# A change to a kernel

A Trainium2 kernel in Tile for eight cores. Each change is traced through the code before it is run; then its result is given, and at the end why.

## The inputs

From the reference program:

~~~python
D_MODEL = 1024
BATCH = 1
SEQ = 1024
DEPTH = 2
CHUNK = 64
ROPE_THETA = 10000.0
NORM_EPS = 1e-6
M_HEADS = 4
M_DQK = 64
M_DV = 128
CONV_K = 4
S_QHEADS = 8
S_KVHEADS = 2
S_HD = 64
S_WINDOW = 128
C_HEADS = 8
C_Q_LORA = 384
C_KV_LORA = 256
C_NOPE = 128
C_ROPE = 64
C_DV = 128
Q_BLOCK = 128
M_QK_W = M_HEADS * M_DQK
M_V_W = M_HEADS * M_DV
S_Q_W = S_QHEADS * S_HD
S_KV_W = S_KVHEADS * S_HD
MIX_EVEN = M_V_W + S_Q_W
MIX_ODD = C_HEADS * C_DV
EVEN_WIDTHS = (M_QK_W, M_QK_W, M_V_W, M_V_W, 2 * M_HEADS, S_Q_W, S_KV_W, S_KV_W, MIX_EVEN)
E_IN = sum(EVEN_WIDTHS)
ODD_WIDTHS = (C_Q_LORA, C_KV_LORA, C_ROPE, MIX_ODD)
O_IN = sum(ODD_WIDTHS)
N_EVEN = (DEPTH + 1) // 2
N_ODD = DEPTH // 2
kernel_name = "hybrid_mlstm_swa_mla_stream"
_drawn_inputs = setup_float32
def setup_float32(seed: int = 0) -> dict:
    key = jax.random.key(0)
    ks = jax.random.split(key, 20)
    nrm = jax.random.normal
    D = D_MODEL
    f_bias = 3.0 + 0.5 * nrm(ks[6], (N_EVEN, M_HEADS))
    i_bias = 0.1 * nrm(ks[7], (N_EVEN, M_HEADS))
    return {
        'x': nrm(ks[0], (BATCH, SEQ, D)),
        'c': nrm(ks[1], (BATCH, D)),
        'ada_w': nrm(ks[2], (DEPTH, D, 3 * D)) * D ** -0.5,
        'ada_b': 0.02 * nrm(ks[3], (DEPTH, 3 * D)),
        'norm_g': 1.0 + 0.1 * nrm(ks[4], (DEPTH, D)),
        'e_w_in': nrm(ks[5], (N_EVEN, D, E_IN)) * D ** -0.5,
        'e_conv_w': nrm(ks[8], (N_EVEN, CONV_K, 2 * M_QK_W)) * CONV_K ** -0.5,
        'e_gate_b': jnp.concatenate([i_bias, f_bias], axis=-1),
        'e_head_g': 1.0 + 0.1 * nrm(ks[9], (N_EVEN, M_V_W)),
        'e_sinks': 0.5 * nrm(ks[10], (N_EVEN, S_QHEADS)),
        'e_w_out': nrm(ks[11], (N_EVEN, MIX_EVEN, D)) * MIX_EVEN ** -0.5,
        'o_w_in': nrm(ks[12], (N_ODD, D, O_IN)) * D ** -0.5,
        'o_q_g': 1.0 + 0.1 * nrm(ks[13], (N_ODD, C_Q_LORA)),
        'o_kv_g': 1.0 + 0.1 * nrm(ks[14], (N_ODD, C_KV_LORA)),
        'o_w_uq': nrm(ks[15], (N_ODD, C_Q_LORA, C_HEADS * (C_NOPE + C_ROPE))) * C_Q_LORA ** -0.5,
        'o_w_ukv': nrm(ks[16], (N_ODD, C_KV_LORA, C_HEADS * (C_NOPE + C_DV))) * C_KV_LORA ** -0.5,
        'o_w_out': nrm(ks[17], (N_ODD, MIX_ODD, D)) * MIX_ODD ** -0.5,
        'final_g': 1.0 + 0.1 * nrm(ks[18], (D,)),
    }
def setup_float32(seed=0):
    import zlib
    import numpy as np
    out = dict(_drawn_inputs(seed))
    spreads = {}
    factors = {'ada_b': 2.777, 'e_head_g': 2.852, 'e_sinks': 8.0, 'o_q_g': 8.0}
    for name, (base, spread) in spreads.items():
        noise = np.random.default_rng([zlib.crc32(name.encode()), seed]).standard_normal(out[name].shape)
        drawn = base * np.exp(spread * noise) if base else spread * noise
        out[name] = __import__('jax').numpy.asarray(drawn.astype(out[name].dtype))
    for name, factor in factors.items():
        out[name] = (out[name] * factor).astype(out[name].dtype)
    return out
def setup_inputs():
    return {k: jnp.asarray(v).astype(jnp.bfloat16) for k, v in setup_float32(0).items()}
~~~

## The kernel

This version passes the check below. Parts that the changes do not touch are left out, as marked.

~~~python
import numpy as np
import ml_dtypes
import concourse.bass as bass
from concourse import mybir
from concourse.kernels.custom_comms.mesh import tile_mesh_allgather_device, tile_mesh_alltoall_device
BF = mybir.dt.bfloat16
F32 = mybir.dt.float32
ALU = mybir.AluOpType
ACT = mybir.ActivationFunctionType
AX = mybir.AxisListType
GROUPS = [list(range(8))]
EPS = 1e-6
ALL = ("core_a", "core_b", "hbm")
def input_shard_spec():
    return {
        "x": (None, ALL, None),
        "ada_w": (None, None, ALL),
        "ada_b": (None, ALL),
        "e_sinks": (None, ALL),
        "o_w_uq": (None, None, ALL),
        "o_w_ukv": (None, None, ALL),
    }
def _const_table():
    ident = np.eye(128)
    rot = np.zeros((128, 128))
    for g in range(2):
        for i in range(32):
            rot[64 * g + 32 + i, 64 * g + i] = -1.0
            rot[64 * g + i, 64 * g + 32 + i] = 1.0
    swa = np.zeros((128, 192))
    swa[0:64, 128:192] = -1e30
    swa[64:128, 0:64] = -1e30
    swa0 = swa.copy()
    swa0[:, 0:64] = -1e30
    s = np.arange(128)
    mls = np.where(s[:, None] > s[None, :], 1e30, 0.0)
    mls4 = np.tile(mls, (1, 4))
    att = np.zeros((128, 128))
    att[0:64, 64:128] = -1e30
    tri = np.where(s[:, None] <= s[None, :], 1.0, 0.0)
    shift = np.zeros((128, 128))
    for i in range(64):
        shift[i, 64 + i] = 1.0
    t = np.concatenate([ident, tri, rot, swa, swa0, mls4, att, shift], axis=1)
    return t.astype(ml_dtypes.bfloat16)
def _rope_table():
    inv = 1.0 / (10000.0 ** (np.arange(0, 64, 2, dtype=np.float32) / 64))
    ang = np.arange(1024, dtype=np.float32)[None, :] * inv[:, None]
    cos = np.tile(np.cos(ang), (4, 1))
    sin = np.tile(np.sin(ang), (4, 1))
    return np.concatenate([cos, sin], axis=1).astype(ml_dtypes.bfloat16)
def kernel(tc, ins, outs):
    nc = tc.nc
    out = outs[0]
    V, S, T, G = nc.vector, nc.scalar, nc.tensor, nc.gpsimd
    ctab = nc.inline_tensor(_const_table(), "ctab")
    rtab = nc.inline_tensor(_rope_table(), "rtab")
    with (
        tc.sbuf_pool(name="sb", bufs=1) as sb,
        tc.sbuf_pool(name="wk", bufs=2) as wk,
        tc.psum_pool(name="psa", bufs=4) as psa,
        tc.psum_pool(name="pst", bufs=2) as pst,
        tc.psum_pool(name="psf", bufs=1) as psf,
        tc.psum_pool(name="pss", bufs=1) as pss,
    ):
        def big(name="a"):
            return psa.tile([128, 512], F32, name=name, tag="a")
        def tpt(name="tp"):
            return pst.tile([128, 8, 128], BF, name=name, tag="tp")
        def fill(name="f"):
            return psf.tile([128, 512], F32, name=name, tag="f")
        smb = pss.tile([128, 512], F32, name="smb")
        SMC = {"pm0": 0, "pm1": 4, "bqk": 8, "pgt": 16, "pb": 32, "pbl": 40, "pul": 48, "pmp": 56, "pbc": 64, "prc": 80, "pr1": 88, "m1": 128, "m2": 264}
        def small(shape, name, tag=None):
            c = SMC[tag or name]
            n = int(np.prod(shape[1:]))
            v = smb[0:shape[0], c:c + n]
            return v.rearrange("p (a b) -> p a b", b=shape[2]) if len(shape) == 3 else v
        warm = sb.tile([128, 2], F32, name="warm")
        V.memset(warm[:], 0.0)
        S.activation(warm[:, 1:2], warm[:, 0:1], ACT.Tanh)
        xr = sb.tile([128, 1024], BF, name="xr")
        nc.sync.dma_start(out=xr[:], in_=ins["x"][0])
        rows = sb.tile([39, 128], BF, name="rows")
        S.dma_start(out=rows[0:8, :], in_=ins["c"][0].rearrange("(k p) -> k p", p=128))
        S.dma_start(out=rows[24:30, :], in_=ins["ada_b"][:, :].rearrange("l (k p) -> (l k) p", p=128))
        idt = sb.tile([128, 256], BF, name="idt")
        nc.sync.dma_start(out=idt[:], in_=ctab[:, 0:256])
        adat = sb.tile([128, 2, 8, 384], BF, name="adat", tag="ada")
        ada = [adat[:, l] for l in range(2)]
        adr = [ins["ada_w"][l].rearrange("(k p) f -> p k f", p=128) for l in range(2)]
        nc.sync.dma_start(out=ada[0], in_=adr[0])
        S.dma_start(out=rows[8:24, :], in_=ins["norm_g"][:, :].rearrange("l (k p) -> (l k) p", p=128))
        pid = nc.sync.partition_id()
        hm = pid // 2
        kvh = pid // 4
        ew = ins["e_w_in"][0].rearrange("(k p) f -> p k f", p=128)
        wrs = sb.tile([128, 2, 8, 386], BF, name="wrs", tag="wrs")
        wr = wrs[:, 0]
        ws = wrs[:, 1]
        GC, VM, VS, QK, SQ = slice(0, 2), slice(2, 66), slice(66, 130), slice(130, 258), slice(258, 386)
        def wload(c0, n, off):
            return nc.sync.dma_start(out=wr[:, :, c0:c0 + n], in_=ew[:, :, bass.ds(off, n)])
        S.dma_start(out=rows[30:33, :], in_=ins["o_q_g"][0].rearrange("(k p) -> k p", p=128))
        S.dma_start(out=rows[33:35, :], in_=ins["o_kv_g"][0].rearrange("(k p) -> k p", p=128))
        wload(0, 1, hm + 1536)
        wload(1, 1, hm + 1540)
        wload(130, 64, hm * 64)
        wload(194, 64, hm * 64 + 256)
        gb = sb.tile([128, 2], BF, name="gb")
        nc.sync.dma_start(out=gb[:, 0:1], in_=ins["e_gate_b"][0:1, bass.ds(hm, 1)].partition_broadcast(128))
        nc.sync.dma_start(out=gb[:, 1:2], in_=ins["e_gate_b"][0:1, bass.ds(hm + 4, 1)].partition_broadcast(128))
        nc.sync.dma_start(out=rows[35:39, 0:64], in_=ins["e_conv_w"][0][:, bass.ds(hm * 64, 64)])
        nc.sync.dma_start(out=rows[35:39, 64:128], in_=ins["e_conv_w"][0][:, bass.ds(hm * 64 + 256, 64)])
        bg = []
        def later(eng, **kw):
            bg.append(eng.dma_start(**kw))
        bg.append(wload(2, 64, pid * 64 + 512))
        bg.append(wload(258, 64, pid * 64 + 1544))
        bg.append(wload(322, 64, kvh * 64 + 2056))
        bg.append(wload(66, 64, kvh * 64 + 2184))
        ct = sb.tile([128, 1280], BF, name="ct")
        later(nc.sync, out=ct[:], in_=ctab[:, 256:1536])
        rt = sb.tile([128, 2, 1024], BF, name="rt")
        later(nc.sync, out=rt[:], in_=rtab[:, :].rearrange("p (a f) -> p a f", a=2))
        sk = sb.tile([128, 1], BF, name="sk")
        later(nc.sync, out=sk[:], in_=ins["e_sinks"][0:1, 0:1].partition_broadcast(128))
        later(nc.sync, out=ada[1], in_=adr[1])
        wo = sb.tile([128, 8, 512], BF, name="wo", tag="wo")
        wz = sb.tile([128, 8, 1024], BF, name="wz", tag="wz")
        later(nc.sync, out=wo[:], in_=ew[:, :, 1024:1536])
        hg = sb.tile([128, 512], BF, name="hg")
        later(nc.sync, out=hg[:], in_=ins["e_head_g"][0:1, :].partition_broadcast(128))
        for h in range(2):
            later(nc.sync, out=wz[:, 4 * h:4 * h + 4, :], in_=ew[:, 4 * h:4 * h + 4, 2312:3336])
        wout0 = sb.tile([128, 8, 1024], BF, name="wout0", tag="wout0")
        eo = ins["e_w_out"][0].rearrange("(k p) f -> p k f", p=128)
        for h in range(2):
            later(nc.sync, out=wout0[:, 4 * h:4 * h + 4, :], in_=eo[:, 4 * h:4 * h + 4, :])
        woi = sb.tile([128, 8, 704], BF, name="woi")
        oi = ins["o_w_in"][0].rearrange("(k p) f -> p k f", p=128)
        for h in range(2):
            later(nc.sync, out=woi[:, 4 * h:4 * h + 4, :], in_=oi[:, 4 * h:4 * h + 4, 0:704])
        wuq = sb.tile([128, 3, 192], BF, name="wuq")
        later(nc.sync, out=wuq[:], in_=ins["o_w_uq"][0].rearrange("(k p) f -> p k f", p=128))
        wukv = sb.tile([128, 2, 256], BF, name="wukv")
        later(nc.sync, out=wukv[:], in_=ins["o_w_ukv"][0].rearrange("(k p) f -> p k f", p=128))
        fg = sb.tile([128, 1024], BF, name="fg")
        later(nc.sync, out=fg[:], in_=ins["final_g"][:].unsqueeze(0).partition_broadcast(128))
        ident = idt[:, 0:128]
        rot = ct[:, 0:128]
        mswa = ct[:, 128:320]
# ... lines 153 to 156 left out
        onesf = sb.tile([128, 128], F32, name="onesf")
        G.memset(onesf[:], 1.0)
        nhalf = sb.tile([128, 4], F32, name="nhalf")
        G.memset(nhalf[:], -0.5)
        onesb = sb.tile([128, 128], BF, name="onesb")
        G.memset(onesb[:], 1.0)
        sel = sb.tile([96, 8, 128], BF, name="sel", tag="t_sel")
        G.memset(sel[:], 0.0)
        Rs = sb.tile([96, 128], BF, name="Rs")
        G.memset(Rs[:], 0.0)
        def rpow(r, n=1):
            G.tensor_tensor(r, r, nhalf[:, 0:n], ALU.pow)
        acc0 = sb.tile([128, 2], F32, name="acc0")
        junk0 = wk.tile([128, 1024], BF, name="junk0", tag="junk")
        S.activation(junk0[:, 0:512], xr[:, 0:512], ACT.Square, scale=1024 ** -0.5, accum_out=acc0[:, 0:1])
        V.tensor_tensor_reduce(junk0[:, 512:1024], xr[:, 512:1024], xr[:, 512:1024], 1.0 / 1024, 0.0, ALU.mult, ALU.add, acc0[:, 1:2])
        r0 = sb.tile([128, 1], F32, name="r0")
        V.tensor_scalar(r0[:], acc0[:, 0:1], acc0[:, 1:2], EPS, ALU.add, ALU.add)
        rpow(r0[:])
        xn = sb.tile([128, 1024], BF, name="xn", tag="t_xn")
        V.tensor_scalar(xn[:, 0:512], xr[:, 0:512], r0[:, 0:1], None, ALU.mult)
        V.tensor_scalar(xn[:, 512:1024], xr[:, 512:1024], r0[:, 0:1], None, ALU.mult)
        xnT = sb.tile([128, 8, 128], BF, name="xnT", tag="t_xnT")
        tp = tpt()
        for k in range(4):
            T.transpose(tp[:, k, :], xn[:, k * 128:(k + 1) * 128], ident)
        V.tensor_copy(xnT[:, 0:4, :], tp[:, 0:4, :])
        tp = tpt()
        for k in range(4, 8):
            T.transpose(tp[:, k, :], xn[:, k * 128:(k + 1) * 128], ident)
        S.copy(xnT[:, 4:8, :], tp[:, 4:8, :])
        smt = sb.tile([128, 40], F32, name="smt")
        tsm = pst.tile([128, 40], BF, name="tsm", tag="tp")
        T.transpose(tsm[:, 0:8], rows[0:8, :], ident[0:8, 0:8])
        V.tensor_copy(smt[:, 0:8], tsm[:, 0:8])
        th = sb.tile([128, 8], F32, name="th")
        S.activation(th[:], smt[:, 0:8], ACT.Tanh, scale=0.5)
        cs0 = sb.tile([128, 8], F32, name="cs0")
        V.scalar_tensor_tensor(cs0[:], th[:], 1.0, smt[:, 0:8], ALU.add, ALU.mult)
        csil = sb.tile([128, 8], BF, name="csil")
        V.tensor_scalar(csil[:], cs0[:], 0.5, None, ALU.mult)
        mods = [sb.tile([128, 8, 3], F32, name=f"mod{l}") for l in range(2)]
        mod_own = sb.tile([128, 6], F32, name="mod_own")
        def gemv(l):
            pm = small([128, 3], f"pm{l}")
            for j in range(3):
                for k in range(8):
                    T.matmul(pm[:, j:j + 1], ada[l][:, k, j * 128:(j + 1) * 128], csil[:, k:k + 1], start=(k == 0), stop=(k == 7))
            V.tensor_tensor(mod_own[:, 3 * l:3 * l + 3], pm[:], smt[:, 24 + 3 * l:27 + 3 * l], ALU.add)
        tsm1 = pst.tile([128, 40], BF, name="tsm1", tag="tp")
        T.transpose(tsm1[:, 0:30], rows[0:30, :], ident[0:30, 0:30])
        V.tensor_copy(smt[:, 8:30], tsm1[:, 8:30])
        gemv(0)
        def mod_a(l):
            mm = mods[l][:].rearrange("p r j -> p (r j)")
            a = sb.tile([128, 8], F32, name=f"a{l}")
            V.scalar_tensor_tensor(a[:], mm[:, 8:16], 1.0, smt[:, 8 + 8 * l:16 + 8 * l], ALU.add, ALU.mult)
            shb = sb.tile([128, 8], BF, name=f"shb{l}")
            V.tensor_copy(shb[:], mm[:, 0:8])
            return a, mm[:, 0:8], mm[:, 16:24], shb
        recs = sb.tile([128, 2, 8, 4, 128], BF, name="recs", tag="recs")
        rec = [recs[:, h] for h in range(2)]
        with tc.collective(replica_groups=GROUPS, shared_outs=[recs[:], mods[0][:]], sems=3) as cc:
            def xsend(h):
                cc.remote_dma_broadcast_einops(rec[h].rearrange("p r k f -> p r (k f)"), xnT[:, 4 * h:4 * h + 4, :].rearrange("p k f -> p (k f)"), remote_sem=cc.sems[h], repeat="R p f -> S p R f")
            xsend(0)
            cc.remote_dma_broadcast_einops(mods[0][:], mod_own[:, 0:3], remote_sem=cc.sems[2], repeat="R p f -> S p R f")
            xsend(1)
            xtrig = cc.last_trigger
            cc.wait_inc(cc.sems[2], 16, acquire=[mods[0][:]])
            cc.wait_inc(cc.sems[0], 16, acquire=[recs[:, 0]])
            cc.wait_inc(cc.sems[1], 16, acquire=[recs[:, 1]])
        for d in bg:
            tc.add_manual_dep(d.ins, xtrig.ins.name, mybir.DependencyInfo(mybir.DependencyClass.Sync, mybir.DependencyReason.DATA), reason="gather first")
        a0, sh0, g0, shb0 = mod_a(0)
        for k in range(8):
            V.tensor_scalar(ws[:, k, QK], wr[:, k, QK], a0[:, k:k + 1], None, ALU.mult)
            S.activation(ws[:, k, GC], wr[:, k, GC], ACT.Copy, scale=a0[:, k:k + 1])
        for k in range(8):
            if k % 2:
# ... lines 237 to 239 left out
        for k in range(8):
            V.tensor_scalar(ws[:, k, 2:130], wr[:, k, 2:130], a0[:, k:k + 1], None, ALU.mult)
        bqk = small([128, 2], "bqk")
        for k in range(8):
            T.matmul(bqk[:, 0:1], wr[:, k, QK], shb0[:, k:k + 1], start=(k == 0), stop=(k == 7))
        for k in range(8):
            T.matmul(bqk[:, 1:2], wr[:, k, SQ], shb0[:, k:k + 1], start=(k == 0), stop=(k == 7))
        bcols = sb.tile([128, 2], F32, name="bcols")
        V.tensor_copy(bcols[:], bqk[:])
        prow = small([128, 130], "prow", "m1")
        for k in range(8):
            T.matmul(prow[:, 0:2], shb0[:, k:k + 1].to_broadcast([128, 128]), wr[:, k, 0:2], start=(k == 0), stop=(k == 7))
        for k in range(8):
            T.matmul(prow[:, 2:130], shb0[:, k:k + 1].to_broadcast([128, 128]), wr[:, k, 2:130], start=(k == 0), stop=(k == 7))
        brow = sb.tile([128, 130], F32, name="brow")
        gbf = sb.tile([128, 2], F32, name="gbf")
        V.tensor_tensor(gbf[:], prow[:, 0:2], gb[:], ALU.add)
        V.tensor_copy(brow[:, 2:130], prow[:, 2:130])
        tsm2 = pst.tile([128, 40], BF, name="tsm2", tag="tp")
        T.transpose(tsm2[:, 0:39], rows[0:39, :], ident[0:39, 0:39])
        V.tensor_copy(smt[:, 30:39], tsm2[:, 30:39])
        diag = sb.tile([128, 4, 128], BF, name="diag")
        for j in range(4):
            V.tensor_scalar(diag[:, j, :], ident, smt[:, 35 + j:36 + j], None, ALU.mult)
        identf = sb.tile([128, 128], F32, name="identf")
        G.tensor_copy(identf[:], ident)
        trif = sb.tile([128, 128], F32, name="trif")
        G.tensor_copy(trif[:], idt[:, 128:256])
        for g in range(3):
            G.tensor_copy(sel[32 * g:32 * g + 8], ident[32 * g:32 * g + 8, 32 * g:32 * g + 8].unsqueeze(2).to_broadcast([8, 8, 128]))
        def xblk(k, b):
            return rec[k // 4][:, b, k % 4, :]
        def xhalf(k, h):
            return rec[k // 4][:, 4 * h:4 * h + 4, k % 4, :]
        pgt = small([128, 8, 2], "pgt")
        for b in range(8):
            for k in range(8):
                T.matmul(pgt[:, b, :], xblk(k, b), ws[:, k, GC], start=(k == 0), stop=(k == 7))
        li = sb.tile([128, 8], F32, name="li")
        fp = sb.tile([128, 8], F32, name="fp")
        V.tensor_scalar(fp[:], pgt[:, :, 1], gbf[:, 1:2], None, ALU.add)
        V.tensor_scalar(li[:], pgt[:, :, 0], gbf[:, 0:1], None, ALU.add)
        af = sb.tile([128, 8], F32, name="af")
# ... lines 283 to 285 left out
        lf = sb.tile([128, 8], F32, name="lf")
        V.scalar_tensor_tensor(lf[:], fp[:], 0.0, af[:], ALU.min, ALU.subtract)
        xq = sb.tile([128, 1028], BF, name="xq", tag="t_xq")
        G.memset(xq[:, 0:4], 0.0)
        pqk = [big("pqk") for h in range(2)]
        for h in range(2):
            for k in range(8):
                T.matmul(pqk[h][:].rearrange("p (r f) -> p r f", r=4), ws[:, k, QK], xhalf(k, h), start=(k == 0), stop=(k == 7))
            S.activation(xq[:, 4 + h * 512:4 + (h + 1) * 512], pqk[h][:], ACT.Identity, bias=bcols[:, 0:1])
        pb = small([128, 8], "pb")
        T.matmul(pb[:], trif[:], lf[:], start=True, stop=True)
        pbl = small([1, 8], "pbl")
        T.matmul(pbl[:], onesf[:, 0:1], lf[:], start=True, stop=True)
        u = sb.tile([128, 8], F32, name="u")
        V.tensor_tensor(u[:], li[:], pb[:], ALU.subtract)
        bcol = sb.tile([128, 8], F32, name="bcol")
        V.tensor_copy(bcol[:], pb[:])
        blr = sb.tile([1, 8], F32, name="blr")
        V.tensor_copy(blr[:], pbl[:])
        pu = small([8, 128], "pu", "m1")
        T.transpose(pu[:], u[:], identf[:])
        U = sb.tile([8, 128], F32, name="U")
        uT = sb.tile([8, 128], F32, name="uT")
        V.tensor_copy(uT[:], pu[:])
        V.tensor_tensor_scan(U[:], uT[:], uT[:], -3e38, ALU.max, ALU.max)
        pul = small([1, 8], "pul")
        T.matmul(pul[:], U[:, 127:128], identf[0:8, 0:8], start=True, stop=True)
        mrow = sb.tile([1, 9], F32, name="mrow")
        V.memset(mrow[:, 0:1], 0.0)
# ... lines 315 to 317 left out
        row2 = sb.tile([1, 16], F32, name="row2")
# ... lines 319 to 322 left out
        R = sb.tile([8, 128], F32, name="R")
        mp = sb.tile([8, 1], F32, name="mp")
# ... lines 325 to 327 left out
        R1 = sb.tile([8, 128], F32, name="R1")
# ... lines 329 to 331 left out
        prc = small([128, 8], "prc")
        T.transpose(prc[:], R[:], identf[0:8, 0:8])
        bc = sb.tile([128, 16], F32, name="bc")
        V.tensor_copy(bc[:], pbc[:])
        ex = sb.tile([128, 4, 8], F32, name="ex")
# ... lines 337 to 342 left out
        qT = sb.tile([64, 1024], BF, name="qT", tag="t_qT")
        kT = sb.tile([64, 1024], BF, name="kT", tag="t_kT")
        for h in range(2):
# ... lines 346 to 348 left out
            tq = wk.tile([128, 512], BF, name="tq", tag="tq")
# ... lines 350 to 353 left out
        for j in range(8):
            T.transpose(tpk[:, j, 0:64], kT[:, j * 128:(j + 1) * 128], ident[0:64, 0:64])
        krow = sb.tile([128, 8, 64], BF, name="krow")
        S.copy(krow[:], tpk[:, :, 0:64])
        def rope(src_fn, outa, outb, name, bias):
            for h in range(2):
                ps = big(name + "x")
                src_fn(ps, h)
                xs = wk.tile([128, 512], BF, name=name + "xs", tag="rxs")
# ... lines 363 to 366 left out
                t1 = wk.tile([128, 512], BF, name=name + "t1", tag="rt1")
                t2 = wk.tile([128, 512], BF, name=name + "t2", tag="rt2")
# ... lines 369 to 375 left out
        qs = sb.tile([64, 1024], BF, name="qs", tag="t_qs")
        ks = sb.tile([64, 1088], BF, name="ks", tag="t_ks")
        G.memset(ks[:, 0:64], 0.0)
        def sproj(ps, h):
            for k in range(8):
                T.matmul(ps[:].rearrange("p (r f) -> p r f", r=4), ws[:, k, SQ], xhalf(k, h), start=(k == 0), stop=(k == 7))
        rope(sproj, qs[:], ks[:, 64:1088], "rs", bcols[:, 1:2])
        vm1 = sb.tile([128, 8, 65], BF, name="vm1")
        G.memset(vm1[:, :, 64:65], 1.0)
        vs = sb.tile([128, 8, 64], BF, name="vs")
# ... lines 386 to 393 left out
        snd = sb.tile([128, 8, 130], BF, name="snd")
        skf = sb.tile([128, 1], F32, name="skf")
        V.tensor_copy(skf[:], sk[:])
        mx = sb.tile([128, 8], F32, name="mx")
        nmx = sb.tile([128, 8], F32, name="nmx")
        rs = sb.tile([128, 8], F32, name="rs")
        est = sb.tile([128, 8], F32, name="est")
        Ps = sb.tile([128, 8, 192], BF, name="Ps", tag="t_Ps")
# ... lines 402 to 418 left out
        D = sb.tile([128, 8, 128], BF, name="D", tag="t_D")
        PT = sb.tile([128, 8, 128], BF, name="PT", tag="t_PT")
        vw = sb.tile([128, 8, 65], BF, name="vw", tag="t_vw")
# ... lines 422 to 434 left out
        PsT = sb.tile([128, 8, 256], BF, name="PsT", tag="t_PsT")
# ... lines 436 to 446 left out
        for b in range(8):
            T.matmul(pov[:, b, :], PsT[:, b, 128:256], vs[:, b, :], start=True, stop=(b == 0))
            if b:
                T.matmul(pov[:, b, :], PsT[64:128, b, 0:128], vs[64:128, b - 1, :], start=False, stop=True)
        V.tensor_tensor(snd[:, :, 64:128], pov, rs[:].unsqueeze(2).to_broadcast([128, 8, 64]), ALU.mult)
        pc = big("pC")
        pcv = pc[0:64, 0:455].rearrange("p (j f) -> p j f", j=7)
        for j in range(7):
            T.matmul(pcv[:, j, :], krow[:, j, :], vw[:, j, :], start=True, stop=True)
        Cf = sb.tile([64, 8, 65], F32, name="Cf", tag="t_snd_")
# ... lines 457 to 459 left out
        Cb = sb.tile([64, 8, 65], BF, name="Cb")
        S.activation(Cb[:, 0:4, :], Cf[:, 0:4, :], ACT.Copy, scale=1.0 / 32)
        S.activation(Cb[:, 4:8, :], Cf[:, 4:8, :], ACT.Copy, scale=1.0 / 32)
        num = sb.tile([128, 8, 65], F32, name="num", tag="t_num")
        hq = sb.tile([128, 8, 64], F32, name="hq", tag="t_hq")
        ssv = sb.tile([128, 8], F32, name="ssv")
        for h in range(2):
# ... lines 467 to 474 left out
            hs = slice(4 * h, 4 * h + 4)
            V.tensor_tensor(num[:, hs, :], piv, w_inter[:, hs].unsqueeze(2).to_broadcast([128, 4, 65]), ALU.mult)
            V.tensor_tensor(num[:, hs, :], num[:, hs, :], pnv, ALU.add)
            S.activation(hq[:, hs, :], num[:, hs, 0:64], ACT.Square)
        dd = sb.tile([128, 8], F32, name="dd")
        V.scalar_tensor_tensor(dd[:], num[:, :, 64], -1.0, num[:, :, 64], ALU.mult, ALU.max)
        V.tensor_tensor(dd[:], dd[:], e_negm, ALU.max)
        V.reciprocal(dd[:], dd[:])
        V.tensor_tensor(snd[:, :, 0:64], num[:, :, 0:64], dd[:].unsqueeze(2).to_broadcast([128, 8, 64]), ALU.mult)
        V.tensor_reduce(ssv[:], hq[:], AX.X, ALU.add)
        V.tensor_tensor(ssv[:], ssv[:], dd[:], ALU.mult)
# ... lines 486 to 488 left out
        gemv(1)
        tile_mesh_allgather_device(tc, mods[1][:], mod_own[:, 3:6], "R p f -> S p R f", replica_groups=GROUPS)
        woiz = sb.tile([128, 8, 1024], BF, name="woiz", tag="recs")
        wout1 = sb.tile([128, 8, 1024], BF, name="wout1", tag="ada")
        oo = ins["o_w_out"][0].rearrange("(k p) f -> p k f", p=128)
        for h in range(2):
            later(nc.sync, out=wout1[:, 4 * h:4 * h + 4, :], in_=oo[:, 4 * h:4 * h + 4, :])
        for h in range(2):
            nc.sync.dma_start(out=woiz[:, 4 * h:4 * h + 4, :], in_=oi[:, 4 * h:4 * h + 4, 704:1728])
        hTo = sb.tile([128, 8, 128], BF, name="hTo", tag="t_hTo")
        for k in range(8):
# ... lines 500 to 503 left out
        def zo(w, c0):
            ps = fill("pz")
            for k in range(8):
                T.matmul(ps[:], hTo[:, k, :], w[:, k, c0:c0 + 512], start=(k == 0), stop=(k == 7))
            t = wk.tile([128, 512], BF, name="tz", tag="tz")
            S.activation(t[:], ps[:], ACT.Tanh, scale=0.5)
            return ps, t
        Gm = sb.tile([128, 512], BF, name="Gm")
        Gs = sb.tile([128, 512], BF, name="Gs")
        _, t = zo(wo, 0)
        g1 = sb.tile([128, 512], BF, name="g1")
        V.scalar_tensor_tensor(g1[:], t[:], 1.0, hg[:], ALU.add, ALU.mult)
        ps, t = zo(wz, 0)
        g2 = sb.tile([128, 512], BF, name="g2")
# ... lines 518 to 521 left out
        xT = sb.tile([128, 8, 128], BF, name="xT")
        xtp = psf.tile([128, 8, 128], BF, name="xtp", tag="f")
        for k in range(8):
            T.transpose(xtp[:, k, :], xr[:, k * 128:(k + 1) * 128], ident)
        S.copy(xT[:], xtp[:])
        a1, sh1, g1c, shb1 = mod_a(1)
        woia = sb.tile([128, 8, 704], BF, name="woia", tag="wrs")
# ... lines 529 to 533 left out
        shw = sb.tile([128, 704], F32, name="shw")
        for c0, n in ((0, 384), (384, 320)):
            ps = fill("psh")
            for k in range(8):
                T.matmul(ps[:, 0:n], shb1[:, k:k + 1].to_broadcast([128, 128]), woi[:, k, c0:c0 + n], start=(k == 0), stop=(k == 7))
            S.copy(shw[:, c0:c0 + n], ps[:, 0:n])
        wuqg = sb.tile([128, 3, 256], BF, name="wuqg")
        G.memset(wuqg[:], 0.0)
        for k in range(3):
            V.tensor_scalar(wuqg[:, k, 0:192], wuq[:, k, :], smt[:, 30 + k:31 + k], None, ALU.mult)
        wukvg = sb.tile([128, 2, 256], BF, name="wukvg")
        for k in range(2):
            V.tensor_scalar(wukvg[:, k, :], wukv[:, k, :], smt[:, 33 + k:34 + k], None, ALU.mult)
        gb1 = sb.tile([128, 1024], BF, name="gb1")
        for h in range(2):
            ps = fill("pg")
            for k in range(4):
                dg = wk.tile([128, 128], BF, name="dg", tag="dg")
                V.tensor_scalar(dg[:], ident, g1c[:, 4 * h + k:4 * h + k + 1], None, ALU.mult)
                T.matmul(ps[:, k * 128:(k + 1) * 128], onesb[:], dg[:], start=True, stop=True)
            S.copy(gb1[:, h * 512:(h + 1) * 512], ps[:])
        rcv = sb.tile([128, 8, 130], BF, name="rcv")
        tile_mesh_alltoall_device(tc, rcv[:], snd[:], replica_groups=GROUPS)
        rst = sb.tile([128, 4], F32, name="rst")
        V.tensor_reduce(rst[:], rcv[:, :, 128:130].rearrange("p (h t) e -> p h t e", t=2), AX.XY, ALU.add)
        V.tensor_scalar(rst[:], rst[:], 16.0 / 128, 16 * EPS, ALU.mult, ALU.add)
        rpow(rst[:], 4)
        y = sb.tile([128, 1024], BF, name="y", tag="t_y")
        y2 = wk.tile([128, 8, 64], BF, name="y2", tag="tq")
        V.tensor_tensor(y[:, 512:1024].rearrange("p (r f) -> p r f", r=8), rcv[:, :, 64:128], Gs[:].rearrange("p (r f) -> p r f", r=8), ALU.mult)
        V.tensor_tensor(y2[:], rcv[:, :, 0:64], Gm[:].rearrange("p (r f) -> p r f", r=8), ALU.mult)
        V.tensor_tensor(y[:, 0:512].rearrange("p (h f) -> p h f", h=4), y2[:].rearrange("p (h t) f -> p h (t f)", t=2), rst[:].unsqueeze(2).to_broadcast([128, 4, 128]), ALU.mult)
        yT = sb.tile([128, 8, 128], BF, name="yT", tag="t_yT")
        for ks_, eng in ((range(4, 8), S.copy), (range(4), V.tensor_copy)):
            tp = tpt("tpy")
            for k in ks_:
                T.transpose(tp[:, k, :], y[:, k * 128:(k + 1) * 128], ident)
            eng(yT[:, ks_[0]:ks_[0] + 4, :], tp[:, ks_[0]:ks_[0] + 4, :])
        x1T = sb.tile([128, 8, 128], F32, name="x1T", tag="t_PsT")
        x1b = sb.tile([128, 8, 128], BF, name="x1b", tag="t_hn")
        sqb = sb.tile([128, 8, 128], BF, name="sqb", tag="t_hq")
        for h in range(2):
            ps = big("pw")
            for j in range(4):
                d = 4 * h + j
                for k in (4, 5, 6, 7, 0, 1, 2, 3):
                    T.matmul(ps[:, j * 128:(j + 1) * 128], wout0[:, k, d * 128:(d + 1) * 128], yT[:, k, :], start=(k == 4), stop=(k == 3))
                V.scalar_tensor_tensor(x1T[:, d, :], ps[:, j * 128:(j + 1) * 128], g0[:, d:d + 1], xT[:, d, :], ALU.mult, ALU.add)
                S.copy(x1b[:, d, :], x1T[:, d, :])
# ... lines 583 to 591 left out
        r1 = sb.tile([128, 1], F32, name="r1")
        V.tensor_scalar(r1[:], pr1[:], 1.0 / 1024, EPS, ALU.mult, ALU.add)
        rpow(r1[:])
        lf32 = sb.tile([128, 704], F32, name="lf32", tag="t_Ps")
        V.scalar_tensor_tensor(lf32[:, 384:704], pl2[:, 0:320], r1[:, 0:1], shw[:, 384:704], ALU.mult, ALU.add)
        V.scalar_tensor_tensor(lf32[:, 0:384], pl1[:, 0:384], r1[:, 0:1], shw[:, 0:384], ALU.mult, ALU.add)
        acq = sb.tile([128, 2], F32, name="acq")
        junk = wk.tile([128, 1024], BF, name="junk", tag="junk")
# ... lines 600 to 603 left out
        lat = sb.tile([128, 768], BF, name="lat", tag="t_xq")
# ... lines 605 to 608 left out
        latT = sb.tile([128, 6, 128], BF, name="latT", tag="t_num")
        cT = sb.tile([128, 2, 8, 3, 128], BF, name="cT", tag="wz")
        for h in (1, 0):
            tp = tpt("tpl")
            for k in range(3):
                T.transpose(tp[:, k, :], lat[:, (3 * h + k) * 128:(3 * h + k + 1) * 128], ident)
            [V.tensor_copy, S.copy][h](latT[:, 3 * h:3 * h + 3, :], tp[:, 0:3, :])
        with tc.collective(replica_groups=GROUPS, shared_outs=[cT[:]], sems=2) as cc:
            for h in (1, 0):
                cc.remote_dma_broadcast_einops(cT[:, h].rearrange("p r k f -> p r (k f)"), latT[:, 3 * h:3 * h + 3, :].rearrange("p k f -> p (k f)"), remote_sem=cc.sems[h], repeat="R p f -> S p R f")
            for h in (1, 0):
                cc.wait_inc(cc.sems[h], 16, acquire=[cT[:, h]])
        def cq(k, s):
            return cT[:, 0, s, k, :]
        def ckv(k, s):
            return cT[:, 1, s, k, :]
        kn = sb.tile([128, 1024], BF, name="kn", tag="t_xnT")
        qn = sb.tile([128, 1024], BF, name="qn", tag="t_xn")
        vv = sb.tile([128, 8, 128], BF, name="vv", tag="t_D")
# ... lines 628 to 638 left out
        qr = sb.tile([64, 1024], BF, name="qr", tag="t_qT")
        kr = sb.tile([64, 1024], BF, name="kr", tag="t_kT")
        def lproj(ps, h):
            pv = ps[:].rearrange("p (r f) -> p r f", r=4)
            T.matmul(pv, shf[0:64, :], cT[0:64, 1, 4 * h:4 * h + 4, 2, :], start=True, stop=False)
            for k in range(3):
                T.matmul(pv, wuqg[:, k, 128:256], cq(k, slice(4 * h, 4 * h + 4)), start=False, stop=(k == 2))
        rope(lproj, qr[:], kr[:], "rl", None)
        for h in range(2):
            ps = big("pqn")
            for k in range(3):
                T.matmul(ps[:].rearrange("p (r f) -> p r f", r=4), wuqg[:, k, 0:128], cq(k, slice(4 * h, 4 * h + 4)), start=(k == 0), stop=(k == 2))
            S.copy(qn[:, h * 512:(h + 1) * 512], ps[:])
        dr1 = sb.tile([128, 128], F32, name="dr1")
        V.tensor_scalar(dr1[:], ident, r1[:, 0:1], None, ALU.mult)
        pr1b = fill("pr1b")
        T.matmul(pr1b[:, 0:128], onesf[:], dr1[:], start=True, stop=True)
        r1b = sb.tile([128, 128], F32, name="r1b")
        S.copy(r1b[:], pr1b[:, 0:128])
        h1T = sb.tile([128, 8, 128], BF, name="h1T", tag="t_y")
        for k in range(8):
            hw = wk.tile([128, 128], F32, name="hw", tag="hw")
            V.scalar_tensor_tensor(hw[:], x1T[:, k, :], a1[:, k:k + 1], r1b[:], ALU.mult, ALU.mult)
            S.activation(h1T[:, k, :], hw[:], ACT.Identity, bias=sh1[:, k:k + 1])
        x1 = sb.tile([128, 1024], F32, name="x1", tag="wo")
        for h in range(2):
            ps = fill("px1")
            for j in range(4):
                T.transpose(ps[:, j * 128:(j + 1) * 128], x1T[:, 4 * h + j, :], identf[:])
            S.copy(x1[:, h * 512:(h + 1) * 512], ps[:])
        zg = sb.tile([128, 8, 128], BF, name="zg", tag="t_hTo")
        for h in range(2):
            ps = fill("pz1")
            for c in range(4):
                for k in range(8):
                    T.matmul(ps[:, c * 128:(c + 1) * 128], woiz[:, k, (4 * h + c) * 128:(4 * h + c + 1) * 128], h1T[:, k, :], start=(k == 0), stop=(k == 7))
            t = wk.tile([128, 512], BF, name="tz1", tag="tz")
            S.activation(t[:], ps[:], ACT.Tanh, scale=0.5)
            V.scalar_tensor_tensor(zg[:, 4 * h:4 * h + 4, :].rearrange("p c f -> p (c f)"), t[:], 1.0, ps[:], ALU.add, ALU.mult)
        SC = 192.0 ** -0.5
        snd2 = sb.tile([128, 8, 128], BF, name="snd2", tag="t_PT")
        Pns = {}
        def scores(i):
            nk = (i + 1) * 128
            qb = slice(i * 128, (i + 1) * 128)
            banks = []
            for c0 in range(0, nk, 512):
# ... lines 686 to 690 left out
                if last:
                    T.matmul(ps[:, w - 128:w], ident, matt, start=False, stop=True)
                banks.append((ps, c0, w))
            mxa = wk.tile([128, 2], F32, name="mxa", tag="mxa")
            for n, (ps, c0, w) in enumerate(banks):
                V.tensor_reduce(mxa[:, n:n + 1], ps[:, 0:w], AX.X, ALU.max)
            nm = wk.tile([128, 1], F32, name="nm", tag="nm")
# ... lines 698 to 701 left out
            P = wk.tile([128, 1024], BF, name="P", tag="junk")
            sums = wk.tile([128, 2], F32, name="sums", tag="sums")
            for n, (ps, c0, w) in enumerate(banks):
                S.activation(P[:, c0:c0 + w], ps[:, 0:w], ACT.Exp, scale=SC, bias=nm[:, 0:1], accum_out=sums[:, n:n + 1])
            rv = wk.tile([128, 1], F32, name="rv", tag="rv")
# ... lines 707 to 711 left out
            Pn = wk.tile([128, 1024], BF, name="Pn", tag="Pn")
            V.tensor_scalar(Pn[:, 0:nk], P[:, 0:nk], rv[:, 0:1], None, ALU.mult)
            Pns[i] = Pn
        def values(i):
            Pn = Pns[i]
            tp = tpt("tpP")
            for j in range(i + 1):
                T.transpose(tp[:, j, :], Pn[:, j * 128:(j + 1) * 128], ident)
            PT2 = wk.tile([128, 8, 128], BF, name="PT2", tag="PT2")
            hh = (2 * (i + 1) + 2) // 3
# ... lines 722 to 727 left out
            S.copy(snd2[:, i, :], po[:])
        order = [7, 6, 5, 4, 3, 2, 1, 0]
        for n, i in enumerate(order):
            scores(i)
            if n:
                values(order[n - 1])
        values(order[-1])
        rcv2 = sb.tile([128, 8, 128], BF, name="rcv2", tag="t_qs")
        tile_mesh_alltoall_device(tc, rcv2[:], snd2[:], replica_groups=GROUPS)
        y1T = sb.tile([128, 8, 128], BF, name="y1T", tag="t_ks")
        for h in range(2):
            V.tensor_tensor(y1T[:, 4 * h:4 * h + 4, :], rcv2[:, 4 * h:4 * h + 4, :], zg[:, 4 * h:4 * h + 4, :], ALU.mult)
        x2 = sb.tile([128, 1024], F32, name="x2", tag="t_sel")
        acc2 = sb.tile([128, 2], F32, name="acc2")
        for h in range(2):
# ... lines 743 to 745 left out
            t = wk.tile([128, 512], F32, name="tw", tag="Pn")
            V.tensor_tensor(t[:], ps[:], gb1[:, h * 512:(h + 1) * 512], ALU.mult)
            V.tensor_tensor(x2[:, h * 512:(h + 1) * 512], t[:], x1[:, h * 512:(h + 1) * 512], ALU.add)
            junk = wk.tile([128, 1024], BF, name="junk2", tag="junk")
            S.activation(junk[:, 0:512], x2[:, h * 512:(h + 1) * 512], ACT.Square, scale=1024 ** -0.5, accum_out=acc2[:, h:h + 1])
        r2 = sb.tile([128, 1], F32, name="r2")
        V.tensor_scalar(r2[:], acc2[:, 0:1], acc2[:, 1:2], EPS, ALU.add, ALU.add)
        rpow(r2[:])
        fin = sb.tile([128, 2, 512], BF, name="fin", tag="t_yT")
        ov = out[0].rearrange("(r p) (h f) -> p r h f", p=128, h=2)
        for h in range(2):
            V.scalar_tensor_tensor(fin[:, h, :], x2[:, h * 512:(h + 1) * 512], r2[:, 0:1], fg[:, h * 512:(h + 1) * 512], ALU.mult, ALU.mult)
            fa = sb.tile([128, 8, 512], BF, name=f"fa{h}", tag=["recs", "wout0"][h])
            tile_mesh_allgather_device(tc, fa[:], fin[:, h, :], "R p f -> S p R f", replica_groups=GROUPS)
            nc.sync.dma_start(out=ov[:, :, h, :], in_=fa[:])
~~~

## The check

Each version is built for the chip and then run in the instruction-level simulator with its race detector on. The run must end, and the outputs must be finite and agree with the reference within bounds. A version can fail by a data race, a semaphore race, a deadlock, NaN or inf, wrong values, a read of memory that it has not written, or a refusal by the build. The simulator fills memory that was never written with NaN and refuses most reads of bytes that still belong to an earlier tile. Tile gives a tile its slot at its first write; tiles of one tag take their slots in the order in which the code first writes them, while other ready work may be reordered; a deadlock over slots is found when the kernel is built.

## Change 1, to the kernel above

~~~diff
--- before.py
+++ after.py
@@ -1,6 +1,8 @@
 import numpy as np
 import ml_dtypes
 import concourse.bass as bass
+from concourse.libnrt import PhysicalAddress, get_dma_mask_from_physical, logical_to_physical_core_id
+from concourse.kernels.custom_comms.operand import DstId, remote_transfer
 from concourse import mybir
 from concourse.kernels.custom_comms.mesh import tile_mesh_allgather_device, tile_mesh_alltoall_device
 BF = mybir.dt.bfloat16
@@ -43,6 +45,12 @@
         shift[i, 64 + i] = 1.0
     t = np.concatenate([ident, tri, rot, swa, swa0, mls4, att, shift], axis=1)
     return t.astype(ml_dtypes.bfloat16)
+def _sel_table():
+    t = np.zeros((96, 8, 128))
+    for g in range(3):
+        for j in range(8):
+            t[32 * g + j, j, :] = 1.0
+    return t.reshape(96, 1024).astype(ml_dtypes.bfloat16)
 def _rope_table():
     inv = 1.0 / (10000.0 ** (np.arange(0, 64, 2, dtype=np.float32) / 64))
     ang = np.arange(1024, dtype=np.float32)[None, :] * inv[:, None]
@@ -54,6 +62,7 @@
     out = outs[0]
     V, S, T, G = nc.vector, nc.scalar, nc.tensor, nc.gpsimd
     ctab = nc.inline_tensor(_const_table(), "ctab")
+    stab = nc.inline_tensor(_sel_table(), "stab")
     rtab = nc.inline_tensor(_rope_table(), "rtab")
     with (
         tc.sbuf_pool(name="sb", bufs=1) as sb,
@@ -101,24 +110,26 @@
         GC, VM, VS, QK, SQ = slice(0, 2), slice(2, 66), slice(66, 130), slice(130, 258), slice(258, 386)
         def wload(c0, n, off):
             return nc.sync.dma_start(out=wr[:, :, c0:c0 + n], in_=ew[:, :, bass.ds(off, n)])
-        S.dma_start(out=rows[30:33, :], in_=ins["o_q_g"][0].rearrange("(k p) -> k p", p=128))
-        S.dma_start(out=rows[33:35, :], in_=ins["o_kv_g"][0].rearrange("(k p) -> k p", p=128))
         wload(0, 1, hm + 1536)
         wload(1, 1, hm + 1540)
         wload(130, 64, hm * 64)
         wload(194, 64, hm * 64 + 256)
-        gb = sb.tile([128, 2], BF, name="gb")
-        nc.sync.dma_start(out=gb[:, 0:1], in_=ins["e_gate_b"][0:1, bass.ds(hm, 1)].partition_broadcast(128))
-        nc.sync.dma_start(out=gb[:, 1:2], in_=ins["e_gate_b"][0:1, bass.ds(hm + 4, 1)].partition_broadcast(128))
-        nc.sync.dma_start(out=rows[35:39, 0:64], in_=ins["e_conv_w"][0][:, bass.ds(hm * 64, 64)])
-        nc.sync.dma_start(out=rows[35:39, 64:128], in_=ins["e_conv_w"][0][:, bass.ds(hm * 64 + 256, 64)])
         bg = []
         def later(eng, **kw):
             bg.append(eng.dma_start(**kw))
+        gb = sb.tile([128, 2], BF, name="gb")
+        later(nc.sync, out=gb[:, 0:1], in_=ins["e_gate_b"][0:1, bass.ds(hm, 1)].partition_broadcast(128))
+        later(nc.sync, out=gb[:, 1:2], in_=ins["e_gate_b"][0:1, bass.ds(hm + 4, 1)].partition_broadcast(128))
+        later(nc.sync, out=rows[35:39, 0:64], in_=ins["e_conv_w"][0][:, bass.ds(hm * 64, 64)])
+        later(nc.sync, out=rows[35:39, 64:128], in_=ins["e_conv_w"][0][:, bass.ds(hm * 64 + 256, 64)])
         bg.append(wload(2, 64, pid * 64 + 512))
         bg.append(wload(258, 64, pid * 64 + 1544))
         bg.append(wload(322, 64, kvh * 64 + 2056))
         bg.append(wload(66, 64, kvh * 64 + 2184))
+        sel = sb.tile([96, 8, 128], BF, name="sel", tag="t_sel")
+        later(nc.sync, out=sel[:].rearrange("p a f -> p (a f)"), in_=stab[:, :])
+        later(nc.sync, out=rows[30:33, :], in_=ins["o_q_g"][0].rearrange("(k p) -> k p", p=128))
+        later(nc.sync, out=rows[33:35, :], in_=ins["o_kv_g"][0].rearrange("(k p) -> k p", p=128))
         ct = sb.tile([128, 1280], BF, name="ct")
         later(nc.sync, out=ct[:], in_=ctab[:, 256:1536])
         rt = sb.tile([128, 2, 1024], BF, name="rt")
@@ -160,8 +171,6 @@
         G.memset(nhalf[:], -0.5)
         onesb = sb.tile([128, 128], BF, name="onesb")
         G.memset(onesb[:], 1.0)
-        sel = sb.tile([96, 8, 128], BF, name="sel", tag="t_sel")
-        G.memset(sel[:], 0.0)
         Rs = sb.tile([96, 128], BF, name="Rs")
         G.memset(Rs[:], 0.0)
         def rpow(r, n=1):
@@ -226,8 +235,10 @@
             cc.wait_inc(cc.sems[2], 16, acquire=[mods[0][:]])
             cc.wait_inc(cc.sems[0], 16, acquire=[recs[:, 0]])
             cc.wait_inc(cc.sems[1], 16, acquire=[recs[:, 1]])
+        def after(inst, first):
+            tc.add_manual_dep(inst.ins, first.ins.name, mybir.DependencyInfo(mybir.DependencyClass.Sync, mybir.DependencyReason.DATA), reason="order")
         for d in bg:
-            tc.add_manual_dep(d.ins, xtrig.ins.name, mybir.DependencyInfo(mybir.DependencyClass.Sync, mybir.DependencyReason.DATA), reason="gather first")
+            after(d, xtrig)
         a0, sh0, g0, shb0 = mod_a(0)
         for k in range(8):
             V.tensor_scalar(ws[:, k, QK], wr[:, k, QK], a0[:, k:k + 1], None, ALU.mult)
@@ -245,7 +256,7 @@
         for k in range(8):
             T.matmul(bqk[:, 1:2], wr[:, k, SQ], shb0[:, k:k + 1], start=(k == 0), stop=(k == 7))
         bcols = sb.tile([128, 2], F32, name="bcols")
-        V.tensor_copy(bcols[:], bqk[:])
+        abias = V.tensor_copy(bcols[:], bqk[:])
         prow = small([128, 130], "prow", "m1")
         for k in range(8):
             T.matmul(prow[:, 0:2], shb0[:, k:k + 1].to_broadcast([128, 128]), wr[:, k, 0:2], start=(k == 0), stop=(k == 7))
@@ -255,22 +266,21 @@
         gbf = sb.tile([128, 2], F32, name="gbf")
         V.tensor_tensor(gbf[:], prow[:, 0:2], gb[:], ALU.add)
         V.tensor_copy(brow[:, 2:130], prow[:, 2:130])
+        identf = sb.tile([128, 128], F32, name="identf")
+        G.tensor_copy(identf[:], ident)
+        trif = sb.tile([128, 128], F32, name="trif")
+        G.tensor_copy(trif[:], idt[:, 128:256])
+        def xblk(k, b):
+            return rec[k // 4][:, b, k % 4, :]
+        def xhalf(k, h):
+            return rec[k // 4][:, 4 * h:4 * h + 4, k % 4, :]
         tsm2 = pst.tile([128, 40], BF, name="tsm2", tag="tp")
-        T.transpose(tsm2[:, 0:39], rows[0:39, :], ident[0:39, 0:39])
+        tr2 = T.transpose(tsm2[:, 0:39], rows[0:39, :], ident[0:39, 0:39])
         V.tensor_copy(smt[:, 30:39], tsm2[:, 30:39])
         diag = sb.tile([128, 4, 128], BF, name="diag")
         for j in range(4):
             V.tensor_scalar(diag[:, j, :], ident, smt[:, 35 + j:36 + j], None, ALU.mult)
-        identf = sb.tile([128, 128], F32, name="identf")
-        G.tensor_copy(identf[:], ident)
-        trif = sb.tile([128, 128], F32, name="trif")
-        G.tensor_copy(trif[:], idt[:, 128:256])
-        for g in range(3):
-            G.tensor_copy(sel[32 * g:32 * g + 8], ident[32 * g:32 * g + 8, 32 * g:32 * g + 8].unsqueeze(2).to_broadcast([8, 8, 128]))
-        def xblk(k, b):
-            return rec[k // 4][:, b, k % 4, :]
-        def xhalf(k, h):
-            return rec[k // 4][:, 4 * h:4 * h + 4, k % 4, :]
+        after(tr2, abias)
         pgt = small([128, 8, 2], "pgt")
         for b in range(8):
             for k in range(8):
@@ -538,7 +548,7 @@
                 T.matmul(ps[:, 0:n], shb1[:, k:k + 1].to_broadcast([128, 128]), woi[:, k, c0:c0 + n], start=(k == 0), stop=(k == 7))
             S.copy(shw[:, c0:c0 + n], ps[:, 0:n])
         wuqg = sb.tile([128, 3, 256], BF, name="wuqg")
-        G.memset(wuqg[:], 0.0)
+        G.memset(wuqg[:, :, 192:256], 0.0)
         for k in range(3):
             V.tensor_scalar(wuqg[:, k, 0:192], wuq[:, k, :], smt[:, 30 + k:31 + k], None, ALU.mult)
         wukvg = sb.tile([128, 2, 256], BF, name="wukvg")
@@ -751,10 +761,19 @@
         r2 = sb.tile([128, 1], F32, name="r2")
         V.tensor_scalar(r2[:], acc2[:, 0:1], acc2[:, 1:2], EPS, ALU.add, ALU.add)
         rpow(r2[:])
-        fin = sb.tile([128, 2, 512], BF, name="fin", tag="t_yT")
-        ov = out[0].rearrange("(r p) (h f) -> p r h f", p=128, h=2)
-        for h in range(2):
-            V.scalar_tensor_tensor(fin[:, h, :], x2[:, h * 512:(h + 1) * 512], r2[:, 0:1], fg[:, h * 512:(h + 1) * 512], ALU.mult, ALU.mult)
-            fa = sb.tile([128, 8, 512], BF, name=f"fa{h}", tag=["recs", "wout0"][h])
-            tile_mesh_allgather_device(tc, fa[:], fin[:, h, :], "R p f -> S p R f", replica_groups=GROUPS)
-            nc.sync.dma_start(out=ov[:, :, h, :], in_=fa[:])
+        fin = sb.tile([128, 1024], BF, name="fin", tag="t_yT")
+        ov = out[0].rearrange("(r p) f -> p r f", p=128)
+        fa = sb.tile([128, 8, 1024], BF, name="fa", tag="recs")
+        V.scalar_tensor_tensor(fin[:, 0:512], x2[:, 0:512], r2[:, 0:1], fg[:, 0:512], ALU.mult, ALU.mult)
+        V.scalar_tensor_tensor(fin[:, 512:1024], x2[:, 512:1024], r2[:, 0:1], fg[:, 512:1024], ALU.mult, ALU.mult)
+        with tc.collective(replica_groups=GROUPS, shared_outs=[fa[:]], sems=1) as cc:
+            for arm in tc.SwitchCoreId([mybir.EngineType.Pool]):
+                rank = arm.logical % 8
+                src = arm.pa.phys
+                dst = logical_to_physical_core_id(arm.logical - rank, arm.node_id_4, trn_type="TRN2")
+                to = PhysicalAddress.from_phys(dst)
+                cc.remote_dma_fused([remote_transfer(dst_ids=[DstId(rid=to.rid, pnc=to.pnc)], dma_engine_mask=get_dma_mask_from_physical(src, dst), remote_sem=cc.sems[0].sem, src=fin[:], dst=fa[:, rank, :])])
+                if rank == 0:
+                    cc.wait_inc(cc.sems[0], 96, acquire=[fa[:]])
+        for q in range(4):
+            [nc.sync, S][q % 2].dma_start(out=ov[:, 2 * q:2 * q + 2, :], in_=fa[:, 2 * q:2 * q + 2, :])
~~~

### Trace

1. The diff, hunk by hunk.
 - New imports, and `_sel_table` inlined as `stab`, [96, 1024] bf16.
 - The loads of `gb` and `rows[30:39]` move into the `bg` list, all on the sync queue. `sel` becomes a DMA from `stab`; its memset and copies go.
 - `after` wraps `add_manual_dep`, and `abias` and `tr2` get a PE-after-DVE edge.
 - `identf`, `trif`, `xblk` and `xhalf` move ahead of `tsm2`.
 - The `wuqg` memset shrinks to columns 192:256.
 - Two final all-gathers become one collective: tile `fa` in tag "recs", one semaphore, a per-core switch on Pool, a wait for 96, and four output DMAs on two queues.

2. Does `stab` hold the old values? The old copy gave sel[32g+i, j, f] = ident[32g+i, 32g+j], which is 1 only for i = j, with i, j < 8; all else was zero. The new loop sets `t[32 * g + j, j, :] = 1.0`. For g=0, j=0 that is row 0; for g=1, j=3, row 35, plane 3; for g=2, j=7, row 71, plane 7. Rows 8..31, 40..63 and 72..95 are zero in both. The reshape to 1024 columns matches `p (a f)`. The DMA writes all 96 partitions, so values and coverage are unchanged. Its readers lie in omitted lines after this write and use the same tile name. `x2` reuses "t_sel" much later.

3. Can the later loads deadlock? Every `bg` DMA waits for `xtrig`, the trigger of `xsend(1)`. That needs `xnT`, and the send before it needs `mod_own`. `mod_own` reads `ada[0]`, `csil` and `smt[:, 24:27]`. `smt` comes from `rows[0:30]`: c on the Act queue, ada_b on Act, norm_g on Act. `adat[:, 0]` and `idt` are sync loads issued before any `bg` entry. The `tsm1` transpose reads `rows[0:30]`, and the moved loads touch rows 30:39, so nothing before the trigger needs a moved load.

4. Moved reads. `gb` is first read by `V.tensor_tensor(gbf[:], prow[:, 0:2], gb[:], ALU.add)`, after the collective in the code and tracked by Tile as read-after-write. `rows[30:39]` is first read by `tr2`, over `rows[0:39]`; 24:30, 30:33, 33:35, 35:39 and the earlier rows are all written under the same name. Tile supplies waits for several DMAs into one tile.

5. Does the manual edge form a cycle? `tr2` waits for `abias`, the copy of `bqk`. `bqk` needs `wr` QK and SQ and `shb0`. None depends on `tsm2`, `smt[:, 30:39]` or `diag`. The SQ columns are themselves `bg` loads, which depend only on `xtrig`. The PE order is bqk matmuls, prow matmuls, then `tr2`; the DVE copy of `bqk` precedes the copy of `tsm2`. The edge points backwards in code order, and neither `abias` nor `xtrig` depends on `tr2`, so it closes no loop.
 `tsm2` keeps its place in the order of first writes of tag "tp". On Pool, `identf` and `trif` read only `idt`, and their readers come later.

6. `wuqg`: columns 0:192 are written for k = 0, 1, 2 by the DVE, 192:256 by Pool. The slices read, 0:128 and 128:256, are covered. The old write-write overlap disappears and no reader loses its ordering.

7. Space for the new tail. `fa` is 8*1024*2 = 16384 bytes per partition; `recs` was 2*8*4*128*2 = 16384, `woiz` 16384. `fin` is 2048 bytes, as `yT` was. No growth. The order in tag "recs" is recs, woiz, fa, and woiz's last read is the `pz1` matmuls, well before `fin`. `yT` is last read by the `pw` matmuls.

8. Shapes. The source `fin[:]` is [128, 1024], and `fa[:, rank, :]` is [128, 1024]. The two DVE ops fill both halves. For q = 0, 1, 3 the DMAs take ranks 0:2, 2:4, 6:8; `ov` is `(r p) f -> p r f`, 8*128 = 1024 rows. Together they cover out once, on SP and Act, which are legal HWDGE issuers.

9. The count 96. In the earlier gather, 16 arrives from 8 senders, two each, consistent with a broadcast that splits sixteen engines among eight targets. Here each sender aims at one target with the engines of `get_dma_mask_from_physical(src, dst)`. If every mask held 16 the sum would be 128, not 96. The Trainium skill says the choice of engine pins the links traversed, and that a die has four cores. Sixteen engines for the four senders on the target's die and eight for the four across gives 64 + 32 = 96. The helper's code is not printed, so this is a fit, not a proof. A count above the true sum would hang; one below it would let core 0 read early.

10. Who receives? `dst = logical_to_physical_core_id(arm.logical - rank, ...)`: for ranks 0, 1 and 7 the target is the core with rank 0. Hence cores 1..7 never receive any byte of `fa`, and only rank 0 has the wait. Yet the four output DMAs stand outside the switch. On cores 1..7 they copy what the slot holds: woiz's finite weights, now under the tile `fa`, which the collective names in `shared_outs`. Is this a never-written read? No: these bytes were written in full by the `woiz` loads. Does the slot still belong to woiz? The collective gives the slot to `fa` before the output DMAs, which depend on it. Whether bytes not physically refreshed are refused, and whether out of cores 1..7 is compared, is in no printed line. This remains the gravest suspicion.

11. Ordering on core 0. The output DMAs read `fa` after the collective, whose Pool arm waits with `acquire=[fa[:]]`. Only one `wait_inc`, on the collective's one semaphore, takes the increments, for the full sum if step 9 holds. Ready signalling sits in the collective. `fin` is not rewritten after the send, so no local write races with it.

12. Forecast. The front half closes: tables equal, dependencies acyclic, reads covered. The riskiest new access is the unconditional read of `fa` on cores that receive nothing, which would be a refused read or wrong values. `shared_outs=[fa[:]]` hands over the slot, and the root's copy is complete behind `cc.wait_inc(cc.sems[0], 96, acquire=[fa[:]])`, a constant that fits the die layout. A pass is somewhat likelier than a failure, with stale reads next and a count-driven hang after that.

Verdict before the run: it passes the check (chance of passing: 60 in 100).

### Result

The version read memory that it had not written, or went out of bounds.

~~~text
concourse.bass_interp.WorkerFailure: Worker process crashed during simulation: 3 (exit code 1), 5 (exit code 1), 7 (exit code 1), 8 (exit code 1)
Worker 3 raised RuntimeError: Attempt to read data for sbuf tensor fa_1657 (id: 233) accessed memory that's potentially conflicting with
- woiz_841 (line 501, id: 99)
(The other workers' errors are in this exception's `raised`, and on stderr.)
~~~

## Why change 1 failed

Another version passed the same check. Against the failing version:

~~~diff
--- before.py
+++ after.py
@@ -685,6 +685,9 @@
             t = wk.tile([128, 512], BF, name="tz1", tag="tz")
             S.activation(t[:], ps[:], ACT.Tanh, scale=0.5)
             V.scalar_tensor_tensor(zg[:, 4 * h:4 * h + 4, :].rearrange("p c f -> p (c f)"), t[:], 1.0, ps[:], ALU.add, ALU.mult)
+        fa = sb.tile([128, 8, 1024], BF, name="fa", tag="recs")
+        for q in range(8):
+            G.memset(fa[:, q, :], 0.0)
         SC = 192.0 ** -0.5
         snd2 = sb.tile([128, 8, 128], BF, name="snd2", tag="t_PT")
         Pns = {}
@@ -763,7 +766,6 @@
         rpow(r2[:])
         fin = sb.tile([128, 1024], BF, name="fin", tag="t_yT")
         ov = out[0].rearrange("(r p) f -> p r f", p=128)
-        fa = sb.tile([128, 8, 1024], BF, name="fa", tag="recs")
         V.scalar_tensor_tensor(fin[:, 0:512], x2[:, 0:512], r2[:, 0:1], fg[:, 0:512], ALU.mult, ALU.mult)
         V.scalar_tensor_tensor(fin[:, 512:1024], x2[:, 512:1024], r2[:, 0:1], fg[:, 512:1024], ALU.mult, ALU.mult)
         with tc.collective(replica_groups=GROUPS, shared_outs=[fa[:]], sems=1) as cc:
~~~

The rule comes from the check: the simulator refuses most reads of bytes that still belong to an earlier tile. The message applies it to `fa` over `woiz`.

In the failing version every core sends `src=fin[:], dst=fa[:, rank, :]` to the core given by `arm.logical - rank`, the one of rank 0. Nothing lands in `fa` on the other seven, and no local instruction writes it there. Its slot, tag "recs", held `woiz` before: 8*1024*2 = 16384 bytes per partition, the same as `fa`. The four output DMAs `in_=fa[:, 2 * q:2 * q + 2, :]` stand outside the switch, so all cores run them, and they are the only printed readers of `fa`. The message does not name the reader; it is likely one of them on a core other than rank 0's.

The wait does not help: `cc.wait_inc` only announces a count, and after the join it holds later accesses but writes no bytes.

The repair's first hunk creates `fa` early and clears eight planes with `G.memset(fa[:, q, :], 0.0)`; the second drops the late tile. This silences the check: those cores then output zeros, and that version passed. On a chip the seven cores of the failing version would output old weights and rank 0's output would be unaffected (not run), so only the checker objects, provided rank 0's output is the one used.

The trace in hindsight. Step 10 found the place and then answered wrongly whether it still belongs to `woiz`: "The collective gives the slot to `fa` before the output DMAs". It judged whose bytes these are by the slot that Tile grants, not by who wrote them. The check's text says that most reads of bytes still belonging to an earlier tile are refused, and `dst` names one target only, so the seven other cores have no writer. That was enough before the run to expect a refusal, so step 10 is false in saying that no printed line bears on whether such bytes are refused. "Never-written" was tested, but the second half of the rule was left open and then weighed as a pass in step 12.

Step 11 is false in saying that the Pool arm waits: `wait_inc` executes nothing there, and the output DMAs carry the wait. Step 10's remark that only rank 0 has the wait holds for the call but not for the output DMAs: after the join they wait for 96 on every core, and the join pads the other arms up to it. Step 3's "Every `bg` DMA" is too wide, without harm: the two `wout1` loads join `bg` after the loop that adds the edge.

Step 9's doubt about 96 is a possible second fault that the passing version shares unchanged. That version passed, so in the simulator the count does not hang or let a read in early; on a chip, not run.

To carry over. When an all-gather becomes a gather to one core, list for every other core who writes each byte of the destination before any read outside the per-core switch. A slot granted through `shared_outs` is not such a write.
